# A change to a kernel

A Trainium2 kernel in raw Bass. Each change is traced through the code before it is run; then its result is given, and at the end why.

## The inputs

From the reference program:

~~~python
D_MODEL = 1024
BATCH = 1
SEQ = 128
DEPTH = 2
DEC_BATCH = 1
DEC_SEQ = 512
PAST_LEN = 128
GRID_W = 64
HY_W = 256
HY_ORDER = 2
N_BANDS = 8
POS_EMB = 1 + 2 * N_BANDS
FILT_HID = 64
N_HEADS = 8
Q_LORA = 256
KV_LORA = 128
NOPE_DIM = 64
ROPE_DIM = 32
V_DIM = 64
ROPE_BASE = 10000.0
Q_BLOCK = 128
FN_GROUPS = 4
FN_GROUP_W = 64
FN_W = FN_GROUPS * FN_GROUP_W
N_BRANCH = 3
D_FF = 2816
EPS = 1e-6
IN_COLS = 3 * HY_W + Q_LORA + KV_LORA + ROPE_DIM + FN_W + N_BRANCH * D_MODEL
kernel_name = 'hybrid_hyena_mla_fnet_diffusion_step'
_drawn_inputs = setup_inputs
def setup_inputs(seed: int = 0) -> dict:
    key = jax.random.key(seed)
    ks = jax.random.split(key, 32)
    f32 = jnp.float32
    def nrm(k, shape, scale=1.0):
        return jax.random.normal(k, shape, f32) * scale
    D = D_MODEL
    return {
        'x_prompt': nrm(ks[0], (BATCH, SEQ, D)),
        'x_sample': nrm(ks[1], (DEC_BATCH, DEC_SEQ, D)),
        'cache_ckv': nrm(ks[2], (DEC_BATCH, DEPTH, PAST_LEN, KV_LORA)),
        'cache_krope': nrm(ks[3], (DEC_BATCH, DEPTH, PAST_LEN, ROPE_DIM)),
        'c': nrm(ks[4], (DEC_BATCH, D)),
        'c_ctx': nrm(ks[5], (D,)),
        'w_ada': nrm(ks[6], (DEPTH, D, 9 * D), 0.5 * D ** -0.5),
        'b_ada': nrm(ks[7], (DEPTH, 9 * D), 0.01),
        'norm_g': 1.0 + nrm(ks[8], (DEPTH, 3, D), 0.05),
        'w_ffn_up': nrm(ks[9], (DEPTH, 2, D, 2 * D_FF), D ** -0.5),
        'w_ffn_down': nrm(ks[10], (DEPTH, 2, D_FF, D), D_FF ** -0.5),
        'w_in': nrm(ks[11], (DEPTH, D, IN_COLS), D ** -0.5),
        'hy_conv_w': nrm(ks[12], (DEPTH, 3, 3 * HY_W), 3 ** -0.5),
        'hy_conv_b': nrm(ks[13], (DEPTH, 3 * HY_W), 0.01),
        'hy_filt_w1': nrm(ks[14], (DEPTH, POS_EMB, FILT_HID), POS_EMB ** -0.5),
        'hy_filt_b1': nrm(ks[15], (DEPTH, FILT_HID), 0.1),
        'hy_filt_w2': nrm(ks[16], (DEPTH, FILT_HID, FILT_HID), FILT_HID ** -0.5),
        'hy_filt_b2': nrm(ks[17], (DEPTH, FILT_HID), 0.1),
        'hy_filt_w3': nrm(ks[18], (DEPTH, FILT_HID, 2 * HY_ORDER * HY_W), FILT_HID ** -0.5),
        'hy_skip': nrm(ks[19], (DEPTH, HY_ORDER, HY_W), 0.5),
        'w_hy_out': nrm(ks[20], (DEPTH, HY_W, D), HY_W ** -0.5),
        'q_norm_g': 1.0 + nrm(ks[21], (DEPTH, Q_LORA), 0.05),
        'w_qb': nrm(ks[22], (DEPTH, Q_LORA, N_HEADS * (NOPE_DIM + ROPE_DIM)), Q_LORA ** -0.5),
        'kv_norm_g': 1.0 + nrm(ks[23], (DEPTH, KV_LORA), 0.05),
        'w_kvb': nrm(ks[24], (DEPTH, KV_LORA, N_HEADS * (NOPE_DIM + V_DIM)), KV_LORA ** -0.5),
        'w_mla_o': nrm(ks[25], (DEPTH, N_HEADS * V_DIM, D), (N_HEADS * V_DIM) ** -0.5),
        'w_fnet': nrm(ks[26], (DEPTH, FN_W, D), FN_W ** -0.5),
        'w_out': nrm(ks[27], (DEPTH, D, D), D ** -0.5),
        'final_g': 1.0 + nrm(ks[28], (D,), 0.05),
    }
def setup_inputs(seed=0):
    import zlib
    import numpy as np
    out = dict(_drawn_inputs(seed))
    spreads = {}
    factors = {'cache_ckv': 8.0,
     'cache_krope': 8.0,
     'b_ada': 3.813,
     'hy_conv_b': 23.735,
     'hy_filt_b1': 6.957,
     'hy_filt_b2': 5.897,
     'q_norm_g': 8.0}
    for name, (base, spread) in spreads.items():
        noise = np.random.default_rng([zlib.crc32(name.encode()), seed]).standard_normal(out[name].shape)
        drawn = base * np.exp(spread * noise) if base else spread * noise
        out[name] = __import__('jax').numpy.asarray(drawn.astype(out[name].dtype))
    for name, factor in factors.items():
        out[name] = (out[name] * factor).astype(out[name].dtype)
    return out
~~~

## The kernel

This version passes the check below. Parts that the changes do not touch are left out, as marked.

~~~python
import math
from contextlib import ExitStack
from itertools import accumulate
import numpy as np
import concourse.bass as bass
import concourse.mybir as mybir
F32 = mybir.dt.float32
F32R = mybir.dt.float32r
ALU = mybir.AluOpType
ACT = mybir.ActivationFunctionType
AX = mybir.AxisListType
P = 128
D = 1024
KT = D // P
TL, TC = 512, 128
T = TL + TC
TH = T // 2
DEPTH = 2
PAST = 128
HYW = 256
NB = 8
FHID = 64
HEADS = 8
# ... lines 24 to 38 left out
FP_W1, FP_W2, FP_B1, FP_B2, NFP = 0, P, 2 * P, 2 * P + 1, 2 * P + 3
ADA_TILES = 72
# ... lines 41 to 80 left out
def walk(n, first=False, last=False):
    steps = [(i, j) for i in range(n) for j in range(2)]
# ... lines 83 to 87 left out
def turn_of(n, first=False):
    return [(i, 1 if first and i in (1, 2) else 0) for i in range(n)]
def head_order():
    order = []
# ... lines 92 to 106 left out
    done, first, fills, out, busy = {}, {}, 0, [], []
    for at, (what, n) in enumerate(order):
# ... lines 109 to 120 left out
    for panel in range(2, 18):
# ... lines 122 to 131 left out
        assert split < first.get(panel, len(order) + 9)
        splits.setdefault(min(split, len(order) - 1), []).append(panel)
    fills = 0
    for at, (what, n) in enumerate(order):
# ... lines 136 to 139 left out
    return out
ROUND_LAG = 5
HEAD_ORDER = head_order()
# ... lines 143 to 160 stand in the diff
TURNS += [("forward", 0, 2), ("channels", 3), ("forward", 0, 3), ("forward", 0, 4), ("channels", 4), ("low_sums",)]
CONVOLVE = [("inverse", 0), ("low_spread",), ("tokens", 0), ("turn", 1), ("tokens", 1), ("forward", 1, 0), ("tokens", 2)]
CONVOLVE += [("forward", 1, 1), ("queries",)] + [("forward", 1, f) for f in range(2, 5)] + [("inverse", 1)]
# ... lines 164 to 172 left out
def program(nc, x, w_ada, w_up, w_down, w_mix, w_qkv, w_gate, w_proj, w_out, tables, small, cst_in, cvec, feats, par,
            w_first, fpar_in, c_cols, y_out, ckv_out, krope_out):
    ctx = ExitStack()
    with ctx:
        def sem(name):
            return ctx.enter_context(nc.semaphore(name))
# ... lines 179 to 186 left out
        (h, raw, whi), at = place(base, ("h", [P, KT, T], F32), ("raw", [P, SLOTS, PANEL], F32), ("whi", [P, SLOTS, PANEL], F32R))
        (wlo,), _ = place(base + 4 * KT * T, ("wlo", [P, SLOTS, PANEL], F32R))
        SM0 = at
        (smh, sml, cs_t, pr, ada, gm), at = place(
            at, ("small_hi", [P, NSM], F32R), ("small_lo", [P, NSM], F32R), ("constants", [P, NCST], F32),
            ("params", [P, NPAR], F32), ("ada_t", [P, DEPTH * ADA_TILES, 2], F32), ("norm_scale", [P, 24, 2], F32))
        (stat, rs, rr, lrs, lrr, inv), at = place(
            at, ("softmax_stats", [P, 16], F32), ("rms", [P, 8], F32), ("inv_rms", [P, 8], F32),
            ("low_rms", [P, 16], F32), ("low_inv_rms", [P, 16], F32), ("inv_l1", [P, 16], F32))
# ... lines 196 to 198 left out
        (xh, xl), at = place(X0, ("x_hi", [P, 8, T], F32R), ("x_lo", [P, 8, T], F32R))
        N0 = at
        (nh, nl), at = place(N0, ("n_hi", [P, KT, T], F32R), ("n_lo", [P, KT, T], F32R))
        W0 = at
        (sg, hf, acc, sq, tn, cb, adaw), end1 = place(
            W0, ("gate_act", [P, 2, T], F32), ("hidden", [P, 2, T], F32), ("sq_sum", [P, T], F32),
            ("squares", [P, T], F32), ("scaled", [P, 2, T], F32), ("c_rows", [P, 2, D], F32), ("w_ada", [P, 2, D], F32))
        ADAW = end1 - 4 * 2 * D
        (ab2,), _ = place(ADAW, ("start_abs_taps2", [P, 5, HYW], F32))
        (w3b, fpar), _ = place(ADAW, ("start_w3", [P, 4 * HYW], F32), ("filter_params", [P, NFP], F32))
        (early, pieces), _ = place(N0, ("w_ada_early", [P, 4, D], F32), ("w_ada_rows", [P, KT, 4 * P], F32))
        (ab1, hid21), _ = place(N0 + 4 * 8 * D, ("start_abs_taps1", [P, 5, HYW], F32), ("start_filter_hidden1", [P, T], F32))
        (tb0, sd0, smraw), _ = place(
            X0, ("start_tables", [P, 2, 4, 2 * P], F32), ("start_taps", [P, 2, 5, 2 * HYW], F32), ("small_raw", [P, NSM], F32))
        (fqp,), _ = place(X0 + 4 * (16 * P + 20 * HYW + NSM), ("freq_pairs", [P, 2, 2, 2 * HYW], F32))
        (mz0, mz20, mk0, mr0), _ = place(
            W0, ("start_sin_h", [P, T], F32), ("start_sin_z", [P, T], F32), ("start_sin_k", [P, T], F32), ("start_sin_r", [P, T], F32))
        (asd0,), _ = place(N0 + 4 * 4 * D + 4 * 4 * P, ("start_taps_abs", [P, 5, 2 * HYW], F32))
        ada_rows = pieces[0:2, 0, :]
        (sq1, fqo), _ = place(W0, ("squares1", [P, T], F32), ("freq_out", [P, 2, 2 * HYW], F32))
        (hid20, ab0), _ = place(base + 4 * KT * T + 4 * (2 * SLOTS - 1) * PANEL,
                                ("start_filter_hidden", [P, T], F32), ("start_abs_taps0", [P, 5, HYW], F32))
        (ft0,), _ = place(base + 4 * KT * T + 4 * (2 * SLOTS - 1) * PANEL + 4 * T, ("start_features", [P, T], F32))
        (qa, kvr, krr), A0 = place(W0, ("q_low", [P, 2, T], F32), ("kv_low", [P, T], F32), ("k_rope_h2", [P, T], F32))
        (qnh, qnl), _ = place(W0, ("qn_hi", [P, 2, T], F32R), ("qn_lo", [P, 2, T], F32R))
# ... lines 224 to 230 left out
        (fnh,), _ = place(X0, ("fnet_in_hi", [P, 2, T], F32R))
        (fah, fal), _ = place(N0, ("fnet_mid_hi", [P, 5, 512], F32R), ("fnet_mid_lo", [P, 5, 512], F32R))
        (fnl,), _ = place(XL, ("fnet_in_lo", [P, 2, T], F32R))
        fqs, _ = place(N0 + 4 * 5 * 4 * HYW, ("filter0_freq", [P, 5, 2 * HYW], F32), ("filter1_freq", [P, 5, 2 * HYW], F32))
        (uh, ul, art), _ = place(base, ("u_hi", [P, 5, HYW], F32R), ("u_lo", [P, 5, HYW], F32R), ("att_scaled", [P, 3, T], F32))
        (yh,), _ = place(X0 + 2 * XT, ("spec_hi", [P, 10, HYW], F32R))
        (yl,), _ = place(XL + 2 * XT, ("spec_lo", [P, 10, HYW], F32R))
        (asq_q,), _ = place(X0 + 6 * XT, ("att_sq_q", [P, 2, T], F32))
        (asq_kv,), _ = place(XL + 6 * XT, ("att_sq_kv", [P, T], F32))
        (krt0,), _ = place(XL, ("k_rope_tmp", [P, TL], F32))
        (pth, ptl), _ = place(base, ("probs_t_hi", [P, 5, TL], F32R), ("probs_t_lo", [P, 5, TL], F32R))
        (vh, vl, krt), _ = place(SM0, ("v_hi", [P, KEYS], F32R), ("v_lo", [P, KEYS], F32R), ("q_rope_tmp", [P, TL], F32))
# ... lines 243 to 245 left out
        (qh,), _ = place(X0 + 6 * XT, ("q_hi", [P, 2, T], F32R))
        (ql,), _ = place(XL + 6 * XT, ("q_lo", [P, 2, T], F32R))
        gate_out, _ = place(CS0, ("gate_out0", [P, T], F32), ("gate_out1", [P, T], F32))
        (pch, pcl), _ = place(PR0 + 4000, ("ctx_probs_hi", [P, TC], F32R), ("ctx_probs_lo", [P, TC], F32R))
        khs, kls = (kh, kh1), (kl, kl1)
        assert max(end1, end3, end4) <= nc.sbuf_usable_end
        (gb, yc, prod), _ = place(W0, ("gates", [P, 3, 3, T], F32), ("mixed", [P, 2, T], F32), ("branch", [P, T], F32))
        tps = ctx.enter_context(nc.psum_tensor("tile_psum", [P, 2, 2, 512], F32))
        mps = ctx.enter_context(nc.psum_tensor("misc_psum", [P, 2, 2, 512], F32))
        def flat(ps, s):
            return ps[:, s].rearrange("p a b -> p (a b)")
        def halves(ap):
            return ap.rearrange("p (a b) -> p a b", a=2)
# ... lines 259 to 266 left out
        squares = (sq, sq1)
# ... lines 268 to 276 left out
        def smat(ap, at, n=P):
# ... lines 278 to 281 left out
        cols_in, cols_on, turned_out, w3_in = sem("c_cols_in"), sem("c_cols_silu"), sem("ada_turned"), [sem(f"w3_in{l}") for l in range(DEPTH)]
# ... lines 283 to 286 left out
        misc_done = [sem(f"misc_done{s}") for s in range(2)]
        misc_free = [sem(f"misc_free{s}") for s in range(2)]
        dve_own = sem("dve_own")
        consts_in, small_in, par_in, fpar_arrived = sem("constants_in"), sem("small_in"), [sem(f"params_in{l}") for l in range(DEPTH)], sem("filter_params_in")
        x_in, c_in, feat_in = sem("x_in"), sem("c_in"), sem("features_in")
# ... lines 292 to 294 left out
        sq_out, sq_used, sum_ready = sem("squares_out"), sem("squares_used"), sem("sq_sum_ready")
# ... lines 296 to 307 left out
        hid_on, taps_ready, abs_on, abs_ready = sem("filter_hidden_ready"), sem("taps_ready"), sem("taps_abs"), sem("abs_taps_ready")
# ... lines 309 to 335 left out
        class Slots:
# ... lines 337 to 343 left out
            def misc(self):
                s, self.miscs = self.miscs % 2, self.miscs + 1
                return Slot(s, misc_done[s], misc_free[s], self.due)
        block = ctx.enter_context(nc.Block())
        @block.tensor
        def _(pe):
# ... lines 350 to 386 left out
            def misc():
                return misc_slot().s
# ... lines 389 to 421 left out
            def pair(i, j, n, hi, lo, each=None, mid=None):
# ... lines 423 to 449 left out
            def spread(j):
                m = norms_open[j]
                pe.wait_ge(inv_ready, due(inv_ready))
                for c, (a, skip) in enumerate(TOKEN_COLS):
                    ins = pe.matmul(mps[:, m.s, 1, a + skip:a + P], rr[:, 3 * j + c:3 * j + c + 1].broadcast_to([P, P]),
                                    ident[:, skip:P], start=True, stop=True)
                ins.then_inc(m.done, 1)
# ... lines 457 to 472 left out
            def ffn(opened=False):
                coming_n = from_norm()
                for c, n in enumerate(CHUNKS):
                    steps = walk(n, first=c == 0)
# ... lines 477 to 487 left out
            def transposes(src):
                for tiles in (range(4), range(4, 5)):
# ... lines 490 to 494 left out
                    ins.then_inc(misc_done[m], 1)
            def filter_mlp(w, src, rows):
                m = misc()
                for j in range(2):
                    ins = pe.matmul(mps[:, m, j, 0:TH], w[rows, :], src[rows, j * TH:(j + 1) * TH],
                                    start=True, stop=True)
                ins.then_inc(misc_done[m], 1)
            def mlp(n, l=0):
                if n == 0:
                    pe.wait_ge(feat_in, due(feat_in, 16))
                    pe.wait_ge(fpar_arrived, 16)
                    filter_mlp(fpar[:, FP_W1:FP_W1 + P], ft0, slice(0, 17))
                else:
                    if l == 0:
# ... lines 509 to 521 stand in the diff
                m = taken(slots.tile())
                for c in range(2):
                    for g, ts in enumerate((range(4), range(4, 5))):
                        at_ = 2 * (2 * c + g)
                        for t in ts:
                            ins = pe.matmul(tps[:, m.s, 0, at_:at_ + 2], ab[:, t, c * P:(c + 1) * P], ones[:, 0:2],
                                            start=t == ts[0], stop=t == ts[-1])
# ... lines 529 to 535 stand in the diff
                m = taken(slots.tile())
                for odd in range(2 if f < 4 else 1):
                    for part, sm in enumerate((SM_C, SM_S)):
                        a = part * HYW
                        out = tps[:, m.s, odd, a:a + HYW]
                        if f < 4:
                            for t in (2 * odd, 2 * odd + 1):
                                ins = pe.matmul(out, tb0[:, part, t, f * P:(f + 1) * P], sd0[:, o, t, a:a + HYW],
                                                start=t == 2 * odd, stop=t == 2 * odd + 1)
                        else:
                            ins = pe.matmul(out, smraw[:, sm:sm + P], sd0[:, o, 4, a:a + HYW], start=True, stop=True)
# ... lines 547 to 556 left out
            mlp(1, 0)
            mlp(1, 1)
            row_products(1).then_inc(rows.done, 1)
            def turn_rows():
                pe.wait_ge(rows.free, rows.free_at)
                m = misc()
                for i in range(4):
                    ins = pe.matmul(mps[:, m, 0, 2 * i:2 * i + 2], ada_rows[:, i * P:(i + 1) * P], ident[0:2, 0:2], start=True, stop=True)
                ins.then_inc(misc_done[m], 1)
            pe.wait_ge(consts_in, due(consts_in, 16))
# ... lines 567 to 578 stand in the diff
            for l in range(DEPTH):
                ffn(l == 0)
                begin(walk(6, first=True), from_norm(), False, KT, nh, nl)
# ... lines 582 to 589 left out
                def to_channels_hi(part, ts, w_of, small_at, each=None):
                    p = panel_hi()
                    for c in range(2):
                        if part == 0:
                            ts.append(taken(slots.tile()))
# ... lines 595 to 606 left out
                def to_channels_lo(p, part, ts, w_of):
                    panel_lo(p)
                    for c in range(2):
# ... lines 610 to 612 left out
                        if part == 1:
                            ins.then_inc(ts[c].done, 1)
# ... lines 615 to 665 left out
                def inverse(o):
                    def w_of(c, part, f):
                        return [x_[:, 2 * f + part, c * P:(c + 1) * P] for x_ in (yh, yl)]
                    ts, spectra = [], coming(spec_ready, 5)
# ... lines 670 to 691 left out
                steps = {"turn": turn, "low_sums": low_sums, "forward": forward, "channels": channels, "low_spread": low_spread,
# ... lines 693 to 700 left out
                keys, vals, turned = [None] * HEADS, None, None
# ... lines 702 to 719 left out
                for what, n in HEAD_ORDER:
# ... lines 721 to 745 left out
                    elif what == "S":
# ... lines 747 to 759 left out
                        ins.then_inc(misc_done[m], 1)
                    elif what == "T":
                        turned = t = taken(slots.head_tile())
# ... lines 763 to 766 left out
                    elif what == "P":
                        for t in (turned, vals):
                            pe.wait_ge(t.free, t.free_at)
# ... lines 770 to 795 left out
        def _(sp):
            due = Due()
            at, tiles_in = [0], [0]
            def ada_load(n):
                for _ in range(n):
                    t = tiles_in[0]
                    if t == DEPTH * ADA_TILES:
                        return
                    tiles_in[0] += 1
                    if t < ADA_DOTS:
                        if t >= 4:
                            sp.wait_ge(ada_used, t - 3)
                        sp.dma_start(early[:, t % 4, :], w_ada[t]).then_inc(early_in[t % 4], 16)
                    elif t < ADA_EARLY:
                        pass
                    else:
                        sp.wait_ge(ada_used, t - 1)
                        if t == ADA_EARLY:
                            sp.wait_ge(l1_ready, DEPTH * 2)
                        sp.dma_start(adaw[:, t % 2, :], w_ada[t]).then_inc(ada_in[t % 2], 16)
            def load(src):
# ... lines 817 to 819 left out
                if p >= SLOTS and KINDS[p - SLOTS] == "prepare":
                    sp.wait_ge(table_kept[PREPARE_OF[p - SLOTS]], 32)
                elif p >= SLOTS:
                    sp.wait_ge(*freed[p - SLOTS])
                if KINDS[p] == "kept":
                    sp.wait_ge(table_kept[TABLE_OF[p]], 32)
                    sp.dma_start(whi[:, s, :].bitcast(F32), t_keep[TABLE_OF[p], 0]).then_inc(loaded[s], 16)
                    sp.dma_start(wlo[:, s, :].bitcast(F32), t_keep[TABLE_OF[p], 1]).then_inc(low_loaded[s], 16)
                else:
                    sp.dma_start(raw[:, s, 0:cols], src).then_inc(loaded[s], 16)
# ... lines 830 to 835 left out
            def ffn(l, f):
                at_up = (l * 2 + f) * HT
                for c, n in enumerate(CHUNKS):
                    for i in range(n):
                        load(w_up[at_up + i])
                        if f == 1 and c == 0 and i == 0:
                            sp.wait_ge(c_kept, 16)
                            sp.wait_ge(y_done, KT * (l + 1))
                            sp.dma_start(cb[:, :, :], c_keep).then_inc(c_back, 16)
                    at_up += n
                    wd = w_down[0] if n == 8 else w_down[1]
                    row = (l * 2 + f) * 8 + 4 * c if n == 8 else (l * 2 + f) * 4
                    for i in range(4):
                        load(wd[row + i])
# ... lines 850 to 856 stand in the diff
                for i in range(6):
                    load(w_mix[l * 6 + i])
                for t in TABLE_ORDER:
# ... lines 860 to 869 left out
            for j in range(2):
                for k in range(KT):
                    sp.wait_ge(y_ready, j * KT + k + 1)
                    sp.dma_start(y_out[:, k, j * TH:(j + 1) * TH], h[:, k, j * TH:(j + 1) * TH]).then_inc(stored, 16)
            sp.wait_ge(stored, 2 * 16 * KT + DEPTH * 16)
            sp.wait_ge(krope_stored, DEPTH * 16)
        @block.gpsimd
# ... lines 877 to 887 stand in the diff
            pool.wait_ge(small_split, 1)
            pool.dma_start(sm_keep[1], sml[:, :].bitcast(F32)).then_inc(small_kept, 16)
            for p, kind in enumerate(KINDS):
# ... lines 891 to 923 left out
        def _(act):
# ... lines 925 to 927 left out
            def round_panel():
                p = at[0]
                at[0] += 1
                if p < len(KINDS) and KINDS[p] != "kept":
                    r, cols = p % SLOTS, WIDTH.get(KINDS[p], PANEL)
                    act.wait_ge(loaded[r], 16 * (p // SLOTS + 1))
                    act.activation(whi[:, r, 0:cols], raw[:, r, 0:cols], ACT.Copy).then_inc(hi_ready, 1)
# ... lines 935 to 945 left out
            def misc():
                return seen(slots.misc())
            def tile2(t, g=False):
                return tps[:, t.s, :, 0:TH]
            def square(m, t=None):
                if t is not None:
                    act.wait_ge(t.free, t.free_at)
                act.activation(sq[:, :], h[:, m, :], ACT.Square).then_inc(sq_out, 1)
            def root(out, width, m, ready):
                act.activation(halves(out), mps[:, m.s, :, 0:TH], ACT.Sqrt, bias=eps, scale=1.0 / width).then_inc(ready, 1)
            hi_made = [0]
            def token_root(j):
# ... lines 958 to 960 left out
                act.activation(rs[:, 3 * j:3 * j + 3], mps[:, m, 0, 0:6:2], ACT.Sqrt, bias=eps, scale=1.0 / D).then_inc(rms_out, 1)
            def norm_hi(layer, i, j, ks):
                for k in ks:
                    act.wait_ge(t_ready, due(t_ready))
                    src = scaled[hi_made[0] % 4]
                    hi_made[0] += 1
                    for a, b, g in HALVES[j]:
                        ins = act.activation(nh[:, k, a:b], src[:, a - j * TH:b - j * TH], ACT.Identity,
                                             bias=ada[:, layer * ADA_TILES + 24 * i + k, g:g + 1])
                    ins.then_inc(hi_out, 1)
                    due(n_ready)
            def squares_of(i, j):
                t = slots.tile()
                act.wait_ge(t.free, t.free_at)
                act.wait_ge(sq_used, due.now(sq_used))
                for m in range(2):
                    act.activation(sq_half[m], h[:, 2 * i + m, j * TH:(j + 1) * TH], ACT.Square).then_inc(sq_out, 1)
# ... lines 978 to 1003 left out
            def ffn(norm, last):
                for c, n in enumerate(CHUNKS):
                    for i, j in walk(n, first=c == 0):
# ... lines 1007 to 1009 left out
                        act.wait_ge(t.free, t.free_at)
                        act.activation(xh[:, i, tok], hf[:, i % 2, tok], ACT.Copy).then_inc(hid_hi, 1)
                        if (i, j) in turn_of(n, first=c == 0):
                            round_panel()
                        catch_up(j)
                        if c == 0 and (i, j) == (0, 0):
                            norm_hi(*norm, 1, range(4))
                        if c == 0 and (i, j) == (1, 0):
                            norm_hi(*norm, 1, range(4, KT))
                    if c == 2:
                        into_h_last(*last)
                    else:
                        into_h()
# ... lines 1023 to 1036 stand in the diff
                    if l or o:
                        act.wait_ge(fq_kept[f], 32 * (2 * l + o))
                    act.activation(fqp[:, f, :, :], tps[:, m.s, :, :], ACT.Copy).then_inc(m.free, 1)
                    act.wait_ge(m.free, m.free_at)
# ... lines 1041 to 1044 left out
                    act.wait_ge(fq_kept[2 + o], 16)
                act.activation(fqo[:, o, :], tps[:, m.s, 0, :], ACT.Copy).then_inc(m.free, 1)
                act.wait_ge(m.free, m.free_at)
# ... lines 1048 to 1072 stand in the diff
            act.wait_ge(cols_in, 16)
            act.activation(ccs[:, :], ccs[:, :], ACT.Silu).then_inc(cols_on, 1)
            act.wait_ge(c_in, due(c_in, 16))
# ... lines 1076 to 1092 stand in the diff
                act.wait_ge(fq_kept[b], 128 if b < 2 else 32)
            for l in range(DEPTH):
                ffn((l, 0), (l, 1))
# ... lines 1096 to 1110 left out
                def low_squares():
# ... lines 1112 to 1114 left out
                    act.activation(asq_kv[:, :], kvr[:, :], ACT.Square).then_inc(asq_ready, 1)
# ... lines 1116 to 1145 left out
                act.activation(halves(kvr[:, :]), tile2(t), ACT.Copy).then_inc(t.free, 1)
                act.wait_ge(t.free, t.free_at)
                low_squares()
                t = tile()
                act.activation(halves(krr[FHID:P, :]), tps[FHID:P, t.s, :, 0:TH], ACT.Copy).then_inc(t.free, 1)
                round_panel()
                act.wait_ge(t.free, t.free_at)
# ... lines 1153 to 1164 left out
                def forward(o, f):
# ... lines 1166 to 1168 left out
                    if (o, f) == (1, 2):
                        act.wait_ge(fn_lo[0].free, fn_lo[0].free_at)
# ... lines 1171 to 1175 left out
                def low_sums():
                    m = tile()
                    act.activation(lrs[:, 0:5], tps[:, m.s, 0, 0:10:2], ACT.Sqrt, bias=eps, scale=1.0 / (2 * P))
                    act.activation(lrs[:, 5:10], tps[:, m.s, 0, 10:20:2], ACT.Sqrt, bias=eps, scale=1.0 / P).then_inc(m.free, 1)
# ... lines 1180 to 1222 left out
                steps = {"turn": turn, "low_sums": low_sums, "forward": forward, "channels": channels, "low_spread": low_spread,
# ... lines 1224 to 1302 left out
        def _(dve):
# ... lines 1304 to 1306 left out
            def split_panel():
                p = at[0]
                at[0] += 1
                if p < len(KINDS) and KINDS[p] != "kept":
                    r, cols = p % SLOTS, WIDTH.get(KINDS[p], PANEL)
                    dve.wait_ge(hi_ready, ROUNDED[p])
                    dve.tensor_tensor(wlo[:, r, 0:cols], raw[:, r, 0:cols], whi[:, r, 0:cols].bitcast(F32), ALU.subtract)\
                        .then_inc(lo_ready, 1)
# ... lines 1315 to 1328 left out
            def misc():
                return seen(slots.misc())
            def tile2(t):
                return tps[:, t.s, :, 0:TH]
            def lo_part(out, src, hi, ready, after=None):
                after = op_hi if after is None else after
# ... lines 1335 to 1347 left out
            def normalise(layer, i, j, m, ks):
                def scale(k):
                    if len(norm_made) >= 4:
                        dve.wait_ge(n_ready, norm_made[-4])
                    norm_made.append(due(n_ready))
                    out = scaled[(len(norm_made) - 1) % 4]
                    for a, b, g in HALVES[j]:
                        at = slice(a - j * TH, b - j * TH)
                        ins = dve.scalar_tensor_tensor(out=out[:, at], in0=h[:, k, a:b], scalar=gm[:, 8 * i + k, g:g + 1],
                                                       in1=mps[:, m.s, 1, at], op0=ALU.mult, op1=ALU.mult)
                    ins.then_inc(t_ready, 1)
                    return out, due(t_ready)
                if ks[0] == 0:
                    seen(m)
                coming = [scale(ks[0])]
                for k in ks:
                    if k != ks[-1]:
                        coming.append(scale(k + 1))
                    t, made = coming.pop(0)
                    dve.wait_ge(t_ready, made)
                    if k + 1 == KT:
                        dve.sem_inc(m.free, 1)
                    dve.wait_ge(hi_out, due(hi_out))
                    for a, b, g in HALVES[j]:
                        ins = dve.scalar_tensor_tensor(out=nl[:, k, a:b], in0=t[:, a - j * TH:b - j * TH],
                                                       scalar=ada[:, layer * ADA_TILES + 24 * i + k, g:g + 1],
                                                       in1=nh[:, k, a:b].bitcast(F32), op0=ALU.add, op1=ALU.subtract)
                    ins.then_inc(n_ready, 1)
# ... lines 1376 to 1411 left out
            def ada_step(n):
                for _ in range(n):
                    ada_tiles(1)
                    if tiles_done[0] == ADA_DOTS:
                        tiles_done[0] = ADA_EARLY
                        dve.sem_inc(ada_used, ADA_EARLY - ADA_DOTS)
                    if tiles_done[0] % 8 == 0 and tiles_done[0] > made[0]:
                        made[0] = tiles_done[0]
                        section((made[0] - 1) // ADA_TILES, (made[0] - 1) % ADA_TILES // 8)
            def sum_squares(i, j):
                tok = slice(j * TH, (j + 1) * TH)
                dve.wait_ge(sq_out, due(sq_out, 2))
# ... lines 1424 to 1428 left out
                ins.then_inc(sq_used, 1)
                dve.wait_ge(sq_used, due(sq_used))
                if i == 3:
                    dve.sem_inc(sum_ready, 1)
            def update(section, i, j):
# ... lines 1434 to 1441 left out
                dve.wait_ge(t.free, t.free_at)
# ... lines 1443 to 1449 left out
            def into_h_last(section, plan, layer, norm):
# ... lines 1451 to 1464 left out
                m0 = open_norm(0)
# ... lines 1466 to 1481 left out
            def ffn(f, norm, m1, last):
                plan = ADA_PLAN[f]
                for c, n in enumerate(CHUNKS):
                    for i, j in walk(n, first=c == 0):
# ... lines 1486 to 1488 left out
                        dve.tensor_tensor(hf[:, i % 2, tok], sg[:, i % 2, tok], tps[:, t.s, 1, 0:TH], ALU.mult).then_inc(t.free, 1)
                        dve.wait_ge(t.free, t.free_at)
# ... lines 1491 to 1497 left out
                        if c == 0 and (i, j) == (0, 0):
                            normalise(*norm, 1, m1, range(4))
                        if c == 0 and (i, j) == (1, 0):
                            normalise(*norm, 1, m1, range(4, KT))
                    if c == 2:
                        m1 = into_h_last(2 if f == 0 else 8, plan[n:], *last)
                    else:
                        into_h(2 if f == 0 else 8, plan[n:])
                    plan = plan[n + 4:]
                return m1
# ... lines 1508 to 1519 stand in the diff
                    dve.wait_ge(sin_out, after)
                own(dve.scalar_tensor_tensor(out=r[:, :], in0=k_[:, :], scalar=-c1, in1=z[:, :], op0=ALU.mult, op1=ALU.add))
                own(dve.scalar_tensor_tensor(out=r[:, :], in0=k_[:, :], scalar=-(2 * math.pi - c1), in1=r[:, :],
                                             op0=ALU.mult, op1=ALU.add))
                dve.tensor_scalar(r[:, :], r[:, :], 3.1415925, -3.1415925, ALU.min, ALU.max).then_inc(sin_in, 1)
            def turn_signs(l):
                dve.wait_ge(w3_in[l], 16)
                w3 = w3b if l else prm("w3")
                for o in range(2):
                    back_rows = w3[FHID:P, (2 * o + 1) * HYW:(2 * o + 2) * HYW]
                    ins = dve.tensor_scalar(back_rows, back_rows, -1.0, None, ALU.mult)
                own(ins)
            def filter_hidden(l):
                dve.wait_ge(sin_out, 2 + l)
                for c in (0, TL):
                    ins = dve.memset((hid20, hid21)[l][FHID:P, c:c + 1], 0.0)
                ins.then_inc(hid_on, 1)
# ... lines 1537 to 1549 stand in the diff
                dve.wait_ge(abs_on, due(abs_on))
                dve.tensor_tensor((ab0, ab1, ab0, ab2)[2 * l + o][:, :, :], asd0[:, :, 0:HYW], asd0[:, :, HYW:], ALU.max).then_inc(abs_ready, 1)
            def small_lo():
                dve.wait_ge(small_hi, due(small_hi))
                dve.tensor_tensor(sml[:, :], smraw[:, :], smh[:, :].bitcast(F32), ALU.subtract).then_inc(small_split, 1)
                dve.wait_ge(small_split, due(small_split))
            def norms(l, o):
                m = tile()
                iv = inv[:, 8 * l + 4 * o:8 * l + 4 * o + 4]
                dve.tensor_scalar(iv, tps[:, m.s, 0, 0:8:2], EPS, None, ALU.add).then_inc(m.free, 1)
                dve.wait_ge(m.free, m.free_at)
                dve.reciprocal(iv, iv).then_inc(l1_ready, 1)
                dve.wait_ge(l1_ready, due(l1_ready))
            for f in tile_free + misc_free + [q_split]:
# ... lines 1564 to 1602 stand in the diff
            dve.wait_ge(par_in[0], 16)
            split_panel()
            for l in range(DEPTH):
                m1 = ffn(0, (l, 0), m1, (l, 1))
# ... lines 1607 to 1628 left out
                for c in range(6):
                    if c == 0:
                        dve.wait_ge(conv_in, due(conv_in, 4))
                        dve.wait_ge(t10.free, t10.free_at)
                        dve.wait_ge(t11.free, t11.free_at)
                    elif c > 1:
                        t = slots.tile()
                        dve.wait_ge(conv_in, due(conv_in, 2))
                        dve.wait_ge(t.free, t.free_at)
# ... lines 1638 to 1681 left out
                def forward(o, f):
# ... lines 1683 to 1690 left out
                    dve.tensor_tensor(p2[:, :, :], u, im, ALU.mult).then_inc(m.free, 1)
                    dve.wait_ge(m.free, m.free_at)
# ... lines 1693 to 1755 left out
                steps = {"turn": turn, "low_sums": low_sums, "forward": forward, "channels": channels, "low_spread": low_spread,
# ... lines 1757 to 1842 left out
                m1 = into_h_last(5, [0] * 4, l, 2)
                m1 = ffn(1, (l, 2), m1, (l + 1, 0))
            finish(1, m1)
def transform_tables():
    def odd(n, at, scale=1.0):
# ... lines 1848 to 1863 left out
    small = np.concatenate([cc, cs, cc.T / TC, cs.T / TC] + bd + [gc, -gs], axis=1)
# ... lines 1865 to 1874 left out
def constants():
# ... lines 1876 to 1885 left out
    sin = np.concatenate([sg * np.sin(a) for a in ang for sg in (-1, 1)], axis=1)
# ... lines 1887 to 1893 left out
    feats = np.zeros((P, T), np.float32)
# ... lines 1895 to 1903 left out
def lay_out(inp):
# ... lines 1905 to 1910 left out
    down, at = [], 0
# ... lines 1912 to 1918 left out
    for l in range(DEPTH):
# ... lines 1920 to 1952 left out
        w3 = inp["hy_filt_w3"][l].reshape(FHID, 2, 2, 1, HYW)
        for way in range(2):
            put("w3", np.tile(w3[:, way], (1, 1, 2, 1)).reshape(FHID, 4 * HYW), way * FHID)
        par.append(p)
    fpar = np.zeros((P, NFP), f)
    for l in range(DEPTH):
        rows = slice(l * FHID, (l + 1) * FHID)
        fpar[:17, FP_W1 + l * FHID:FP_W1 + (l + 1) * FHID] = inp["hy_filt_w1"][l]
        fpar[rows, FP_W2:FP_W2 + P] = np.tile(inp["hy_filt_w2"][l], (1, 2))
        fpar[rows, FP_B1] = inp["hy_filt_b1"][l]
        fpar[:, FP_B2 + l] = np.tile(inp["hy_filt_b2"][l], 2)
    x = np.concatenate([inp["x_sample"][0], inp["x_prompt"][0]], axis=0)
    cv = np.stack([inp["c"][0], inp["c_ctx"]], axis=0)
    tables, small = transform_tables()
    cst, feats = constants()
# ... lines 1968 to 1971 left out
    out = dict(x=feature_major(x), w_ada=w_ada, w_up=w_up, w_down8=w_down8, w_down6=w_down6, w_mix=np.stack(w_mix),
               w_qkv=np.stack(w_qkv), w_gate=np.stack(w_gate), w_proj=np.stack(w_proj), w_out=np.stack(w_out), tables=tables, small=small, cst=cst,
               cvec=cv, feats=feats, par=np.stack(par), w_first=w_first, fpar=fpar, c_cols=cv.reshape(2, KT, P).transpose(2, 1, 0).reshape(P, 2 * KT))
# ... lines 1975 to 1992 left out
~~~

## The check

Each version is built for the chip and then run in the instruction-level simulator with its race detector on. The run must end, and the outputs must be finite and agree with the reference within bounds. A version can fail by a data race, a semaphore race, a deadlock, NaN or inf, wrong values, a read of memory that it has not written, or a refusal by the build. The simulator fills memory that was never written with NaN and refuses most reads of bytes that still belong to an earlier tile.

## Change 1, to the kernel above

~~~diff
--- before.py
+++ after.py
@@ -143,18 +143,22 @@
 PROJECTIONS = [(1, 2, 4), (2, 6, 2), (0, 0, 2)]
 def first_order():
     orders = [(l, o) for l in range(DEPTH) for o in range(2)]
-    def taps(n, ts):
-        return [("taps", *orders[n], t) for t in ts] if n < len(orders) else []
-    def after(n, what):
-        return [(what, *orders[n])] if n < len(orders) else []
-    fill = [[3 * [("ada",)], [("ada",)]], [2 * [("ada",)], [("squares", 0, 2), ("ada",)]],
-            [[("ada",), ("squares", 2, 4), ("ada",)], [("small",), ("squares", 4, 6), ("ada",), ("squares", 6, 8)]]]
-    steps = taps(0, range(5)) + after(0, "abs") + [("turned",), ("ada",)]
-    for n, order in enumerate(orders[:3]):
-        steps += taps(n + 1, range(2)) + [("filter", *order, 0)] + fill[n][0][:1] + taps(n + 1, range(2, 4)) + after(n, "max")
-        steps += [("filter", *order, 1)] + fill[n][0][1:] + after(n, "norms") + taps(n + 1, range(4, 5)) + after(n + 1, "abs")
-        steps += [("filter", *order, 4)] + fill[n][1]
-    steps += [("sums",), ("filter", 1, 1, 0), ("max", 1, 1), ("spread",), ("filter", 1, 1, 1), ("filter", 1, 1, 4), ("norms", 1, 1)]
+    ada = [("ada",)]
+    def taps(n, t, count):
+        return [("taps", *orders[n], t, count)]
+    def at(n, what, *which):
+        return [(what, *orders[n], *which)]
+    beside = [[[("chain",)], at(0, "max") + [("add", 0)] + ada, ada * 2],
+              [ada * 2, [("add", 1)] + at(1, "max"), ada + [("add", 2)] + ada],
+              [ada * 2, [("add", 3)] + at(2, "max"), ada * 2]]
+    steps = taps(0, 0, 2) + taps(0, 2, 2) + taps(0, 4, 1) + at(0, "abs") + [("turned",)] + ada
+    for n in range(3):
+        steps += [("square", (0, 1, 3)[n])] + at(n, "filter", 0) + beside[n][0] + taps(n + 1, 0, 2)
+        steps += [("round",)] * (n == 1) + [("small",)] * (n == 2)
+        steps += at(n, "filter", 1) + beside[n][1] + [("square", 2)] * (n == 1) + taps(n + 1, 2, 2)
+        steps += [("round",)] * (n == 2) + at(n, "filter", 4) + at(n, "norms") + beside[n][2] + taps(n + 1, 4, 1) + at(n + 1, "abs")
+    steps += [("sums",)] + at(3, "filter", 0) + at(3, "max") + [("spread", 0, 4)] + at(3, "filter", 1) + [("spread", 4, KT)]
+    steps += at(3, "filter", 4) + at(3, "norms")
     return steps
 FIRST_ORDER = first_order()
 TURNS = [("turn", 0), ("channels", 0), ("channels", 1), ("forward", 0, 0), ("channels", 2), ("forward", 0, 1)]
@@ -509,13 +513,15 @@
                         pe.wait_ge(sin_out, 1)
                     rows = slice(l * FHID, (l + 1) * FHID)
                     filter_mlp(fpar[:, FP_W2:FP_W2 + P], mz0, rows)
-            def raw_taps(l, o, t):
-                if (o, t) == (0, 0):
+            def raw_taps(l, o, t0, n):
+                if (o, t0) == (0, 0):
                     pe.wait_ge(hid_on, l + 1)
                 m = misc()
                 w3 = w3b[:, o * 512:(o + 1) * 512] if l else prm("w3", o * 512, (o + 1) * 512)
-                pe.matmul(mps[:, m, 0, :], (hid20, hid21)[l][:, t * P:(t + 1) * P], w3, start=True, stop=True)\
-                    .then_inc(misc_done[m], 1)
+                for i in range(n):
+                    t = t0 + i
+                    ins = pe.matmul(mps[:, m, i, :], (hid20, hid21)[l][:, t * P:(t + 1) * P], w3, start=True, stop=True)
+                ins.then_inc(misc_done[m], 1)
             def l1_norms(l, o):
                 ab = (ab0, ab1, ab0, ab2)[2 * l + o]
                 pe.wait_ge(abs_ready, 2 * l + o + 1)
@@ -529,7 +535,7 @@
                 ins.then_inc(m.done, 1)
             def first_filter(l, o, f):
                 if f == 0:
-                    pe.wait_ge(taps_ready, due(taps_ready, 5))
+                    pe.wait_ge(taps_ready, due(taps_ready, 3))
                     if l == o == 0:
                         pe.wait_ge(start_tables, due(start_tables, 32))
                         pe.wait_ge(small_in, due(small_in, 16))
@@ -567,12 +573,13 @@
             def first_sums():
                 token_sums(0)
                 token_sums(1)
-            def first_spread():
-                spread(0)
-                spread(1)
+            def first_spread(a, b):
+                if a == 0:
+                    spread(0)
+                    spread(1)
             def nothing(*which):
                 pass
-            first = {"abs": nothing, "max": nothing, "small": nothing, "squares": nothing, "ada": nothing, "taps": raw_taps, "norms": l1_norms,
+            first = {"abs": nothing, "max": nothing, "small": nothing, "square": nothing, "add": nothing, "round": nothing, "chain": nothing, "ada": nothing, "taps": raw_taps, "norms": l1_norms,
                      "filter": first_filter, "sums": first_sums, "spread": first_spread, "turned": turn_rows}
             for what, *which in FIRST_ORDER:
                 first[what](*which)
@@ -850,7 +857,8 @@
             for half in range(2):
                 sp.dma_start(pieces[:, 4 * half:4 * half + 4, :], w_first[4 * half:4 * half + 4].rearrange("k p c -> p k c"))\
                     .then_inc(piece_in[half], 16)
-                ada_load(1)
+            ada_load(2)
+            sp.wait_ge(start_tables, 32)
             ada_load(2)
             for l in range(DEPTH):
                 ffn(l, 0)
@@ -877,11 +885,10 @@
         def _(pool):
             due = Due()
             W3 = PAR["w3"][0]
-            pool.wait_ge(w3_in[0], 16)
+            pool.wait_ge(start_tables, 32)
+            pool.dma_start(h[:, :, :], x).then_inc(x_in, 16)
+            pool.dma_start(smraw[:, :], small).then_inc(small_in, 16)
             pool.dma_start(w3b[:, :], par[1][:, W3:]).then_inc(w3_in[1], 16)
-            pool.dma_start(smraw[:, :], small).then_inc(small_in, 16)
-            pool.wait_ge(consts_in, 16)
-            pool.dma_start(h[:, :, :], x).then_inc(x_in, 16)
             pool.dma_start(pr[:, 0:W3], par[0][:, 0:W3]).then_inc(par_in[0], 16)
             pool.wait_ge(small_hi, 1)
             pool.dma_start(sm_keep[0], smh[:, :].bitcast(F32)).then_inc(small_kept, 16)
@@ -1023,14 +1030,11 @@
             def split_hi(out, src, ready=op_hi):
                 act.activation(out, src, ACT.Copy).then_inc(ready, 1)
             def sin(hidden):
-                slots.misc()
                 act.wait_ge(sin_in, due(sin_in))
                 act.activation(hidden[:, :], mr0[:, :], ACT.Sin).then_inc(sin_out, 1)
             def first_small():
                 act.wait_ge(small_in, due(small_in, 16))
                 split_hi(smh[:, :], smraw[:, :], small_hi)
-                round_panel()
-                round_panel()
             def first_filter(l, o, f):
                 m = tile()
                 if f < 4:
@@ -1048,25 +1052,25 @@
                 act.dma_start(fq_keep[l, o, f], fqo[:, o, :]).then_inc(fq_kept[2 + o], 16)
             def first_abs(l, o):
                 n = 2 * l + o
-                act.wait_ge(taps_ready, 5 * (n + 1))
+                act.wait_ge(taps_ready, 3 * (n + 1))
                 if n:
                     act.wait_ge(abs_ready, n)
                 act.activation(asd0[:, :, :], sd0[:, o, :, :], ACT.Abs).then_inc(abs_on, 1)
-            def first_squares(m0, m1):
-                if m0 == 0:
+            def first_square(pair):
+                if pair == 0:
                     act.wait_ge(x_in, due(x_in, 16))
-                for m in range(m0, m1):
-                    if m >= 2:
+                for m in range(2):
+                    if pair:
                         act.wait_ge(sq_used, due(sq_used))
-                    act.activation(squares[m % 2][:, :], h[:, m, :], ACT.Square).then_inc(sq_out, 1)
-                if m1 == KT:
+                    act.activation(squares[m][:, :], h[:, 2 * pair + m, :], ACT.Square).then_inc(sq_out, 1)
+                if pair == 3:
                     due(sq_used, 2)
             W3 = PAR["w3"][0]
+            act.dma_start(fpar[:, :], fpar_in).then_inc(fpar_arrived, 16)
+            act.dma_start(ft0[0:17, :], feats[0:17, :]).then_inc(feat_in, 16)
             act.dma_start(ccs[:, :], c_cols).then_inc(cols_in, 16)
-            act.dma_start(ft0[0:17, :], feats[0:17, :]).then_inc(feat_in, 16)
-            act.dma_start(fpar[:, :], fpar_in).then_inc(fpar_arrived, 16)
+            act.dma_start(cb[:, :, :], cvec.partition_broadcast(P)).then_inc(c_in, 16)
             act.dma_start(pr[:, W3:], par[0][:, W3:]).then_inc(w3_in[0], 16)
-            act.dma_start(cb[:, :, :], cvec.partition_broadcast(P)).then_inc(c_in, 16)
             act.dma_start(cs_t[:, :], cst_in).then_inc(consts_in, 16)
             for part in range(2):
                 act.dma_start(tb0[:, part, :, :], tables[part].rearrange("p (t c) -> p t c", t=4)[:, :, 0:2 * P]).then_inc(start_tables, 16)
@@ -1076,17 +1080,20 @@
             act.activation(cb[:, :, :], cb[:, :, :], ACT.Silu).then_inc(silu_out, 1)
             act.wait_ge(silu_out, due(silu_out))
             act.dma_start(c_keep, cb[:, :, :]).then_inc(c_kept, 16)
+            for _ in range(3):
+                slots.misc()
             sin(mz0)
             sin(hid20)
-            sin(hid21)
             t = tile()
             act.activation(ada_rows[:, :], tps[0:2, t.s, 0, :], ACT.Copy).then_inc(t.free, 1)
             def first_sums():
                 token_root(0)
                 token_root(1)
+            def nothing(*which):
+                pass
             first = {"taps": lambda *which: slots.misc(), "turned": slots.misc, "norms": lambda *which: slots.tile(), "filter": first_filter,
-                     "sums": first_sums, "spread": lambda: norm_hi(0, 0, 0, range(KT)), "abs": first_abs, "max": lambda *which: None, "small": first_small,
-                     "squares": first_squares, "ada": lambda: None}
+                     "sums": first_sums, "spread": lambda a, b: norm_hi(0, 0, 0, range(a, b)), "abs": first_abs, "max": nothing, "small": first_small,
+                     "square": first_square, "add": nothing, "round": round_panel, "chain": lambda: sin(hid21), "ada": nothing}
             for what, *which in FIRST_ORDER:
                 first[what](*which)
             for b in range(4):
@@ -1508,12 +1515,13 @@
             decay = cst("decay")
             R, R2 = slice(NOPE, QK), slice(QK, P)
             rope = cst("rope")
-            def mlp(bias, after):
+            def chain_in(bias):
                 m = misc()
+                dve.tensor_scalar(halves(mz20[:, :]), mps[:, m.s, :, 0:TH], bias, None, ALU.add).then_inc(m.free, 1)
+                dve.wait_ge(m.free, m.free_at)
+            def chain(after):
                 magic, c1 = 1.5 * 2 ** 23, 6.28125
                 z, k_, r = mz20, mk0, mr0
-                dve.tensor_scalar(halves(z[:, :]), mps[:, m.s, :, 0:TH], bias, None, ALU.add).then_inc(m.free, 1)
-                dve.wait_ge(m.free, m.free_at)
                 own(dve.tensor_scalar(k_[:, :], z[:, :], 1 / (2 * math.pi), magic, ALU.mult, ALU.add))
                 own(dve.tensor_scalar(k_[:, :], k_[:, :], magic, None, ALU.subtract))
                 if after:
@@ -1537,13 +1545,17 @@
             first_slots = {}
             def first_filter(l, o, f):
                 first_slots[l, o, f] = slots.tile()
-            def first_taps(l, o, t):
+            def first_taps(l, o, t, n):
+                if (l, o, t) == (1, 0, 0):
+                    filter_hidden(1)
                 m = misc()
                 if l and t == 0:
                     seen(first_slots[0, o, 4])
                     dve.wait_ge(abs_on, o + 1)
-                dve.tensor_tensor(sd0[:, o, t, :].rearrange("p (a c) -> p a c", a=2), mps[:, m.s, 0, :].rearrange("p (a c) -> p a c", a=2),
-                                  decay[:, t * HYW:(t + 1) * HYW].unsqueeze(1).broadcast_to([P, 2, HYW]), ALU.mult).then_inc(taps_ready, 1)
+                out = sd0[:, o, t:t + n, :].rearrange("p t (a c) -> p t a c", a=2)
+                raw_ = mps[:, m.s, 0:n, :].rearrange("p t (a c) -> p t a c", a=2)
+                by = decay[:, t * HYW:(t + n) * HYW].rearrange("p (t c) -> p t c", t=n).unsqueeze(2).broadcast_to([P, n, 2, HYW])
+                dve.tensor_tensor(out, raw_, by, ALU.mult).then_inc(taps_ready, 1)
                 dve.wait_ge(taps_ready, due(taps_ready))
                 dve.sem_inc(m.free, 1)
             def first_max(l, o):
@@ -1564,39 +1576,43 @@
                 dve.sem_inc(f, 1)
             own(dve.memset(acc[:, :], 0.0))
             dve.wait_ge(fpar_arrived, 16)
-            mlp(fpar[:, FP_B1:FP_B1 + 1], 0)
+            chain_in(fpar[:, FP_B1:FP_B1 + 1])
+            chain(0)
             turn_signs(0)
-            mlp(fpar[:, FP_B2:FP_B2 + 1], 0)
+            chain_in(fpar[:, FP_B2:FP_B2 + 1])
+            chain(0)
+            chain_in(fpar[:, FP_B2 + 1:FP_B2 + 2])
             filter_hidden(0)
-            mlp(fpar[:, FP_B2 + 1:FP_B2 + 2], 2)
             dve.wait_ge(silu_out, due(silu_out))
-            ada_step(1)
-            filter_hidden(1)
-            turn_signs(1)
             slots.tile()
+            def first_chain():
+                turn_signs(1)
+                chain(2)
             def first_turned():
                 m = misc()
                 dve.tensor_copy(ada[:, ADA_DOTS:ADA_EARLY, :].rearrange("p t g -> p (t g)"), mps[:, m.s, 0, 0:8]).then_inc(m.free, 1)
                 dve.wait_ge(m.free, m.free_at)
             dve.wait_ge(consts_in, due(consts_in, 16))
-            def first_squares(m0, m1):
-                for m in range(m0, m1):
+            def first_add(pair):
+                for m in range(2):
                     dve.wait_ge(sq_out, due(sq_out))
-                    dve.tensor_tensor(acc[:, :], acc[:, :], squares[m % 2][:, :], ALU.add).then_inc(sq_used, 1)
+                    dve.tensor_tensor(acc[:, :], acc[:, :], squares[m][:, :], ALU.add).then_inc(sq_used, 1)
                     dve.wait_ge(sq_used, due(sq_used))
-                if m1 == KT:
+                if pair == 3:
                     dve.sem_inc(sum_ready, 1)
                     dve.sem_inc(sum_ready, 1)
             opened = []
             def first_sums():
-                split_panel()
                 opened.extend([open_norm(0), open_norm(1)])
-            def first_spread():
-                normalise(0, 0, 0, opened[0], range(KT))
+            def first_spread(a, b):
+                normalise(0, 0, 0, opened[0], range(a, b))
+                if b == KT:
+                    split_panel()
             def nothing(*which):
                 pass
             first = {"taps": first_taps, "abs": nothing, "max": first_max, "norms": norms, "filter": first_filter, "sums": first_sums, "turned": first_turned,
-                     "spread": first_spread, "squares": first_squares, "small": small_lo, "ada": lambda: ada_step(1)}
+                     "spread": first_spread, "square": nothing, "add": first_add, "round": nothing, "chain": first_chain, "small": small_lo,
+                     "ada": lambda: ada_step(1)}
             for what, *which in FIRST_ORDER:
                 first[what](*which)
             m1 = opened[1]
~~~

### Trace

1. Hunks in order.
 - `first_order` is rewritten: taps in groups (0,2), (2,2), (4,1), and new steps "square", "add", "round" and "chain".
 - PE `raw_taps` writes banks 0..n-1 of one `mps` slot. `first_filter` counts `taps_ready` by 3. `first_spread(a, b)` spreads only when a is 0.
 - SP: `ada_load(2)`, a wait on `start_tables` 32, then `ada_load(2)`.
 - Pool: x, small and w3b are loaded behind `start_tables`.
 - ACT: three `slots.misc()` up front, `sin(hid21)` moved to "chain", squares by pair, rounding moved, DMAs reordered.
 - DVE: `mlp` becomes `chain_in` and `chain`; `filter_hidden(1)`, `turn_signs(1)` and `split_panel` move; taps are a 4-D multiply.

2. Misc slots must be counted alike. PE takes 3 (mlp), 3 taps, turned, then 3 taps per later order. ACT takes 3, then one per "taps" and one for turned. DVE takes one per `chain_in`, per tap and for turned. PE's third mlp reuses slot 0, released by the first `chain_in`'s `m.free`. All three engines walk one list, so parity holds.

3. `taps_ready`: DVE increments once per group, so 3, 6, 9, 12. PE takes 3 per order at f = 0. ACT waits `3 * (n + 1)`. The groups of order n+1 all precede `abs` n+1 and filter (n+1, 0). No old 5 remains in the printed lines.

4. Is the new tap multiply legal? For (0,2), out is [P,2,2,256] in `sd0`, in0 is the same shape over two PSUM banks (contiguous, 4 KiB), and in1 is decay[0:512] viewed as [P,2,1→2,256] with step 0. That is a partition dim plus three, with one PSUM and one SBUF input. For t=4, n=1, decay[1024:1280] fits the 1280 columns. PE writes each bank with its own start=True, 512 fp32 each, so one matmul stays in one bank. `ins.then_inc` sits on the last matmul; TensorE matmuls complete in order, as the Trainium skill's TensorE page says. The slot is freed after `taps_ready` is waited for.

5. Does z survive the split of `mlp`? z = `mz20` is floats 640..1279 of W0. Between the third `chain_in` and `chain(2)` run `filter_hidden(0)`, taps of order 0, abs 0, turned, one ada, square 0, filter (0,0,0) and `turn_signs(1)`.
 - Square 0 writes `sq1`, floats 0..639, and `sq`, floats 3200..3839: neither is z.
 - `fqo` covers floats 640..1663, which is z and part of `mk0`. It is first written at filter (0,0,4). ACT passes `sin(hid21)` first, which waits for the third `sin_in`, the last chain instruction. Closed.
 - The ada scratch is left out. `ffn` also carries an ada plan while `sg` and `hf` are live at these addresses, which speaks against scratch there.

6. `sq1` is also `mz0`, which PE reads in `mlp(1, 1)`. Square 0 now comes much earlier. Can it overtake that read? ACT first does `t = tile()` for `row_products(1).then_inc(rows.done, 1)`, which follows `mlp(1, 1)` on PE. The copy from PSUM needs that done count, and the matmuls finish in order. The read is over.

7. `mr0`: `chain(2)` waits `sin_out` 2 before writing r, so `sin(hid20)` has read it. The second `chain(0)` is behind PE's mlp(1,0), which waits `sin_out` 1. z is rewritten by the third `chain_in` only after the second chain's z read under `own`.

8. `hid21`: ACT's `sin_out` reaches 3 in iteration 0. `filter_hidden(1)` waits for 3 at taps (1,0,0), in iteration 1. PE waits `hid_on` 2 for the same group. `turn_signs(1)`, which waits `w3_in[1]`, ends under `own` before that. Pool issues w3b behind `start_tables`, and ACT starts those DMAs before any of its waits. No cycle.

9. Squares run 0, 1, 2, 3: pair 2 is added in iteration 1, pair 3 opens iteration 2. ACT waits `sq_used` 1,2 / 3,4 / 5,6 and then counts to 8. Adds run 0, 1, 2, 3. DVE reaches add 1 without needing square 2, so ACT's wait at pair 2 is met. Pair 3's add raises `sum_ready` twice, as the removed `m1 == KT` branch did.

10. Ada steps. Old: 1 + 1 + 4 + 3 + 3 = 12. New: 1 + 3 + 4 + 4 = 12, and the last is before "sums". The step index for the 8-tile section shifts from iteration 1's first group to iteration 1's end. Its body is left out.

11. `sd0` reuse: taps (1,0,0) see filter slot (0,0,4) and `abs_on` 1; taps (1,1,0) see (0,1,4) and `abs_on` 2. Both lie earlier in the list. `asd0`: abs n waits `abs_ready` n, and max n-1 sits in iteration n-1 before abs n. `ab0` is rewritten at max 2, after DVE's norms 0 waited for PE's read.

12. Rounding. ACT now waits for panel 0 in iteration 1. Could SP be held by `ada_used`? DVE can do 6 ada steps before it needs ACT past that round: norms (0,1) needs the tile slot of filter (0,1,1), freed after the round. SP has four unguarded tiles first, and tile t needs only t-3, so up to tile 9 may be asked for. Part of the body of `load` is left out, but `load(w_up[at_up + i])` is the first call after the four. Round 2 is reached with 10 steps available. The `whi` slots are 0 and 1; `hid20` and `ab0` lie in the last `whi` slot.

13. Tail. `spread(0,4)` does `seen(m)`, and release happens at k + 1 == KT in the second half, as `ffn` also splits it. nl k = 0..3 covers N0 floats 5120..7679, over `asd0`; DVE has read `asd0` in max 3. nh covers `early` after the last ada step. `split_panel` runs after the spread and still waits `hi_ready`. ACT and DVE interleave the halves alike.

14. Removed waits. Pool no longer waits `consts_in` before x, so ACT no longer gets it through `x_in`. ACT's `eps` use in `token_root` follows `taps_ready` waits, and DVE raised those after its own `consts_in` wait. h and w3b share no start buffer visible in the printed placements. The full DMA counts (32, 16) are waited for, so no partial completion is taken as done.

15. Weighing. No fault is met on the printed lines. The riskiest new access is `sq1` written over `mz0`, with z held across other steps; the rows tile wait and the `sin_in` wait before `fqo` close both. What remains open is SP's hidden load order and the ada section body. The forecast is a pass.

Verdict before the run: it passes the check (chance of passing: 83 in 100).

### Result

The version passed the check. It also gave the right result on a Trainium2 chip.

## Why change 1 passed

A near version read memory that it had not written, or went out of bounds:

~~~text
RuntimeError: Attempt to read data for sbuf tensor norm_scale_58 (id: 15) accessed memory that's uninitialized
~~~

From that version to this one:

~~~diff
--- before.py
+++ after.py
@@ -150,5 +150,5 @@
         return [(what, *orders[n], *which)]
     beside = [[[("chain",)], at(0, "max") + [("add", 0)] + ada, ada * 2],
-              [ada * 2, [("add", 1)] + at(1, "max"), ada + [("add", 2)]],
+              [ada * 2, [("add", 1)] + at(1, "max"), ada + [("add", 2)] + ada],
               [ada * 2, [("add", 3)] + at(2, "max"), ada * 2]]
     steps = taps(0, 0, 2) + taps(0, 2, 2) + taps(0, 4, 1) + at(0, "abs") + [("turned",)] + ada
~~~

The change most easily breaks in the number of `("ada",)` steps. Before it, one direct `ada_step(1)`, one step beside `("turned",)`, then 4, 3 and 3 made 12. The direct call is removed, so the list alone must give 12: 1 before the loop, then 3, 4 and 4.

`ada_step` acts by threshold. At `ADA_DOTS` it jumps to `ADA_EARLY`, four tiles on, since `first_turned` copies 8 columns, two per tile. It calls `section` only when `tiles_done[0] % 8 == 0`. SP asks `l1_ready` to be `DEPTH * 2` before tile `ADA_EARLY`, and the last `norms` ends the list, so every step in the list must be a dot tile. That fits `ADA_DOTS` 12 and `ADA_EARLY` 16, though their definitions are left out.

With 12 steps the count ends at 16 and the second `section` runs before `normalise(0, 0, 0, opened[0], range(a, b))` reads `gm`. The near version has 3 steps in iteration 1, 11 in all. It never jumps, so `section` has run once, at 8. Its message names uninitialized `norm_scale`, the tensor bound to `gm`. That the read is the `scalar=gm[...]` in `normalise` is likely. The one differing line restores the step. The rule is in the code: all 12 ada steps of the list must precede the first spread.

The trace in hindsight. The forecast was right. Step 10 decided it: it recounted 12 steps before and after, and correctly put the eighth at iteration 1's end. It treated the section body as left out and did not say that a total of eleven steps would leave part of `gm` unwritten, although the printed `ada_step` shows the jump and the modulo. Step 14 says "h and w3b share no start buffer visible in the printed placements"; `w3b` and `ab2` are both placed at `ADAW`. The order is still safe, since `ab2` is first written at max (1,1), after all the taps. Steps 5 and 12 rested on left-out lines: the ada scratch, and part of the body of `load`. The pass settles both doubts for this version.

To carry over. When start-up work is re-dealt among the slots of a schedule, recount each kind of step over the whole list, including calls removed outside it. Then check that any threshold such as `% 8 == 0` is still reached before the first reader of what it produces.
